# A change to a kernel

A Trainium2 kernel in Tile for eight cores. Each change is traced through the code before it is run; then its result is given, and at the end why.

## The inputs

From the reference program:

~~~python
D_MODEL = 2048
BATCH = 1
SEQ = 256
DEPTH = 2
NORM_EPS = 1e-6
MLSTM_HEADS = 8
MLSTM_DQK = D_MODEL // 16
MLSTM_DV = D_MODEL // 8
MLSTM_CHUNK = 64
SSD_D_INNER = D_MODEL
SSD_HEADDIM = 64
SSD_HEADS = SSD_D_INNER // SSD_HEADDIM
SSD_STATE = 128
SSD_GROUPS = 8
SSD_CONV = 4
SSD_CHUNK = 128
ATTN_HEADS = 16
ATTN_HEAD_DIM = D_MODEL // ATTN_HEADS
MOBA_BLOCK = 256
MOBA_TOPK = 3
MOBA_Q_CHUNK = 16
ROPE_THETA = 10000.0
D_FF = (8 * D_MODEL + 3 * 256 - 1) // (3 * 256) * 256
MLSTM_QK_W = MLSTM_HEADS * MLSTM_DQK
MLSTM_V_W = MLSTM_HEADS * MLSTM_DV
SSD_BC_W = SSD_GROUPS * SSD_STATE
SSD_XBC_W = SSD_D_INNER + 2 * SSD_BC_W
IN_SPLITS = (MLSTM_QK_W, MLSTM_QK_W, MLSTM_V_W, MLSTM_V_W, MLSTM_HEADS, MLSTM_HEADS,
             SSD_D_INNER, SSD_XBC_W, SSD_HEADS)
IN_COLS = sum(IN_SPLITS)
MIX_W = MLSTM_V_W + SSD_D_INNER
kernel_name = 'hybrid_mlstm_ssd_moba_block'
~~~

The reference program's inputs, by name, type and shape, before any split over the cores:

~~~text
x: bfloat16 [1, 256, 2048]
l0_norm_mix: bfloat16 [2048]
l0_w_in: bfloat16 [2048, 12336]
l0_mlstm_gate_bias: bfloat16 [16]
l0_mlstm_norm: bfloat16 [2048]
l0_ssd_conv_w: bfloat16 [4, 4096]
l0_ssd_conv_b: bfloat16 [4096]
l0_ssd_dt_bias: bfloat16 [32]
l0_ssd_a_log: bfloat16 [32]
l0_ssd_d: bfloat16 [32]
l0_ssd_norm: bfloat16 [2048]
l0_w_out: bfloat16 [4096, 2048]
l0_norm_ffn: bfloat16 [2048]
l0_ffn_gate: bfloat16 [2048, 5632]
l0_ffn_up: bfloat16 [2048, 5632]
l0_ffn_down: bfloat16 [5632, 2048]
l1_norm_mix: bfloat16 [2048]
l1_w_qkv: bfloat16 [2048, 6144]
l1_w_o: bfloat16 [2048, 2048]
l1_norm_ffn: bfloat16 [2048]
l1_ffn_gate: bfloat16 [2048, 5632]
l1_ffn_up: bfloat16 [2048, 5632]
l1_ffn_down: bfloat16 [5632, 2048]
final_norm: bfloat16 [2048]
~~~

## The kernel

This version passes the check below. Parts that the changes do not touch are left out, as marked.

~~~python
import numpy as np
import concourse.tile as tile
from concourse import mybir, bass
BF = mybir.dt.bfloat16
F32 = mybir.dt.float32
H16 = mybir.dt.float16
ALU = mybir.AluOpType
AF = mybir.ActivationFunctionType
AX = mybir.AxisListType
A8 = ("core_a", "core_b", "hbm")
EPS = 1e-6
HS = 2.0 ** -5
NEG = -1.0e30
GROUPS = [list(range(8))]
def input_shard_spec():
    col = (None, A8)
    return {
# ... lines 18 to 27 left out
        "l1_w_o": col,
# ... lines 29 to 42 left out
def kernel(tc, ins, outs):
    nc = tc.nc
    V, S, P, T, SP = nc.vector, nc.scalar, nc.gpsimd, nc.tensor, nc.sync
    pid = SP.partition_id()
# ... lines 47 to 49 left out
    with (
        tc.manual_schedule(engines={ET.PE, ET.Pool, ET.SP, ET.DVE, ET.Activation}),
        tc.sbuf_pool(name="wts", bufs=1) as wp,
        tc.sbuf_pool(name="cst", bufs=1) as cp,
        tc.sbuf_pool(name="xch", bufs=1) as xp,
        tc.sbuf_pool(name="wk", bufs=1) as wk,
        tc.psum_pool(name="acc", bufs=4) as pacc,
        tc.psum_pool(name="sm", bufs=4) as psm,
    ):
        def acc(shape, dt=F32, name="acc"):
            return pacc.tile(shape, dt, tag="acc", name=name)
        def sm(shape, dt=F32, name="sm"):
            return psm.tile(shape, dt, tag="sm", name=name)
        ident = cp.tile([128, 128], BF, name="ident")
        tri = cp.tile([128, 256], BF, name="tri")
        maskp = cp.tile([128, 2, 128], F32, name="maskp")
        maskb = cp.tile([128, 128], BF, name="maskb")
        ones = cp.tile([128, 128], BF, name="ones")
        onesf = cp.tile([128, 128], F32, name="onesf")
        identf = cp.tile([128, 128], F32, name="identf")
        identh = cp.tile([128, 128], H16, name="identh")
        mhalf = cp.tile([128, 2], F32, name="mhalf")
        P.memset(ident[:], 0.0)
        P.affine_select(out=ident[:], in_=ident[:], compare_op=ALU.not_equal, fill=1.0,
                        base=0, pattern=[[-1, 128]], channel_multiplier=1)
        V.memset(ones[:], 1.0)
        V.memset(onesf[:], 1.0)
        V.memset(mhalf[:], -0.5)
# ... lines 78 to 85 stand in the diff
            while n > 0 and paced[n - 1][1] <= left:
# ... lines 87 to 95 stand in the diff
                ld(t[:, k:k + 4], src[:, k:k + 4], us)
        x = ins["x"]
        stg = xp.tile([128, 6, 2048], BF, name="stg", tag="hb")
        xn = [stg[:, 0], stg[:, 1]]
        sqj, sqj2 = stg[:, 2], stg[:, 3]
        xT = stg[:, 4:6].bitcast(H16).rearrange("p a (k t) -> p (a k) t", t=256)
        s0 = xp.tile([128, 8256], BF, name="s0", tag="mx")
        cdg = s0[:, 0:2048].rearrange("p (i f) -> p i f", i=16)
        wg = s0[:, 2048:2816].rearrange("p (k f) -> p k f", k=16)
        gst = wk.tile([48, 128], BF, name="gst")
        win = ins["l0_w_in"].rearrange("(k p) c -> p k c", p=128)
        cw = ins["l0_ssd_conv_w"]
        cb = ins["l0_ssd_conv_b"]
        xcut = (0, 512, 1280, 2048)
        for c0, c1 in zip(xcut, xcut[1:]):
            SP.dma_start(out=xn[0][:, c0:c1], in_=x[0, 0:128, c0:c1])
            S.dma_start(out=xn[1][:, c0:c1], in_=x[0, 128:256, c0:c1])
            if c0 == 0:
                SP.dma_start(out=gst[0:16, :], in_=ins["l0_norm_mix"].rearrange("(k p) -> k p", p=128))
        warm = wk.tile([128, 2], F32, name="warm")
        S.activation(warm[:], mhalf[:], AF.Exp)
# ... lines 117 to 127 left out
        def ld_in(w, c0, n, step):
            for k in range(0, 16, step):
                SP.dma_start(out=w[:, k:k + step], in_=win[:, k:k + step, bass.ds(pid * n + c0, n)])
        ld_in(wxs, 8208, 256, 4)
        SP.dma_start(out=brow[:, 0:16], in_=ins["l0_mlstm_gate_bias"][:].unsqueeze(0))
        SP.dma_start(out=brow[:, 16:48], in_=ins["l0_ssd_dt_bias"][:].unsqueeze(0))
        SP.dma_start(out=brow[:, 48:52], in_=ins["l0_ssd_a_log"][:].unsqueeze(0))
        SP.dma_start(out=brow[:, 52:56], in_=ins["l0_ssd_d"][:].unsqueeze(0))
# ... lines 136 to 140 left out
        for i, nm in enumerate(gains):
            SP.dma_start(out=gst[36 + 2 * i:38 + 2 * i, :], in_=ins[nm].rearrange("(i p) -> i p", p=128))
# ... lines 143 to 146 left out
        for b in range(2):
            SP.dma_start(out=xo[:, b, :], in_=x[0, b * 128:(b + 1) * 128, bass.ds(pid * 256, 256)])
        rope = cp.tile([128, 2, 256], H16, name="rope")
        SP.dma_start(out=rope[:].rearrange("p c t -> p (c t)"), in_=rope_dram[:, :])
        wout = wp.tile([128, 32, 256], BF, name="wout")
        wov = ins["l0_w_out"].rearrange("(k p) c -> p k c", p=128)
# ... lines 153 to 156 left out
        def load_gu(l, c):
            c0, c1 = CH[c]
            t = wp.tile([128, 2, 16, c1 - c0], BF, name=f"gu{c}", tag=f"gu{c}")
            for i, nm in enumerate(("gate", "up")):
                src = ins[f"l{l}_ffn_{nm}"].rearrange("(k p) c -> p k c", p=128)[:, :, c0:c1]
                step = 4 - 2 * c
                for k in range(0, 16, step):
                    ld(t[:, i, k:k + step], src[:, k:k + step], 0.8 - 0.1 * c)
            gu[l, c] = t
        def load_down(l):
            d = ins[f"l{l}_ffn_down"].rearrange("(r q) c -> r q c", r=8)
            wdn = [wp.tile([128, 8, 256], BF, name=f"wdn{j}", tag=f"d{j}") for j in range(5)]
            wdh = wp.tile([128, 4, 256], BF, name="wdh", tag="dh")
            for j in range(5):
                for r in range(0, 8, 4):
                    ld(wdn[j][:, r:r + 4], d[r:r + 4, j * 128:(j + 1) * 128, :].rearrange("r p c -> p r c"))
            for u in range(2):
                ld(wdh[u * 64:(u + 1) * 64, :, :],
                   d.rearrange("(q u) n c -> u n q c", u=2)[u, 640:704, :, :], 0.4)
            return wdn, wdh
        load_gu(0, 0)
        load_gu(0, 1)
        def rstd_col(out, ss, mult, eps):
            n = ss.shape[-1]
            V.tensor_scalar(out=out, in0=ss, scalar1=mult, scalar2=eps, op0=ALU.mult, op1=ALU.add)
            P.tensor_tensor(out=out, in0=out, in1=mhalf[:, 0:n], op=ALU.pow)
        def diag(col):
            dg = wk.tile([128, 128], F32, name="dg", tag="dg", bufs=2)
            V.tensor_scalar(out=dg[:], in0=identf[:], scalar1=col, scalar2=None, op0=ALU.mult)
            return dg
        def rep_row(out_ps, col):
            T.matmul(out_ps, lhsT=onesf[:], rhs=diag(col)[:], start=True, stop=True)
        def rep2(name, cols):
            ps = sm([128, 256], name=name)
# ... lines 191 to 202 stand in the diff
        dgs = [wk.tile([128, 128], BF, name=f"dgs{b}") for b in range(2)]
        def square_sums(i):
            c = slice(xcut[i], xcut[i + 1])
            S.activation(sqj[:, c], xn[0][:, c], AF.Square, accum_out=ssq[:, i, 0:1])
            V.scalar_tensor_tensor(out=sqj2[:, c], in0=xn[1][:, c], scalar=1.0, in1=xn[1][:, c],
                                   op0=ALU.mult, op1=ALU.mult, accum_out=ssq[:, i, 1:2])
        square_sums(0)
        ppid = P.partition_id()
        P.dma_start(out=gst[16:24, :], in_=cw[:, bass.ds(ppid * 256, 256)].rearrange("j (i p) -> j i p", p=128))
        P.dma_start(out=gst[24:28, :], in_=cw[:, bass.ds(ppid * 128 + 2048, 128)])
        P.dma_start(out=gst[28:32, :], in_=cw[:, bass.ds(ppid * 128 + 3072, 128)])
        P.dma_start(out=gst[32:34, :], in_=cb[bass.ds(ppid * 256, 256)].rearrange("(i p) -> i p", p=128))
        P.dma_start(out=gst[34:35, :], in_=cb[bass.ds(ppid * 128 + 2048, 128)].unsqueeze(0))
        P.dma_start(out=gst[35:36, :], in_=cb[bass.ds(ppid * 128 + 3072, 128)].unsqueeze(0))
        rstd_col(sc0[:], ssq[:, 0, :], 1.0 / xcut[1], EPS)
        P.memset(tri[:], 1.0)
        P.affine_select(out=tri[:, 0:128], in_=tri[:, 0:128], compare_op=ALU.is_ge, fill=0.0,
                        base=0, pattern=[[1, 128]], channel_multiplier=-1)
        P.memset(maskp[:], 0.0)
        P.affine_select(out=maskp[:], in_=maskp[:], compare_op=ALU.is_ge, fill=NEG,
# ... lines 223 to 230 left out
        for b in range(2):
            V.tensor_tensor(out=dgs[b][:], in0=ident[:], in1=sc0b[:, b:b + 1].to_broadcast([128, 128]), op=ALU.mult)
        gp = sm([128, 48], BF, name="gp")
# ... lines 234 to 247 left out
        gps = [acc([128, 48], name=f"ps_g{b}") for b in range(2)]
# ... lines 249 to 251 left out
        for k in range(16):
            pt = (acc if k % 3 == 2 else sm)([128, 256], name="pt")
            for b in range(2):
                T.matmul(pt[:, b * 128:(b + 1) * 128], lhsT=xn[b][:, k * 128:(k + 1) * 128], rhs=dgs[b][:], start=True, stop=True)
            if k % 2 == 0:
                S.activation(xT[:, k, :], pt[:], AF.Copy, scale=gmix[:, k:k + 1])
            else:
                V.tensor_scalar(out=xT[:, k, :], in0=pt[:], scalar1=gmix[:, k:k + 1], scalar2=None, op0=ALU.mult)
# ... lines 260 to 271 left out
        bp = sm([128, 56], name="bp")
        T.matmul(bp[:], lhsT=ones[0:1, :], rhs=brow[:, 0:56], start=True, stop=True)
        V.tensor_copy(bsb[:], bp[:])
        V.tensor_tensor(out=rs0[:], in0=rs0[:], in1=rt0[:], op=ALU.mult)
# ... lines 276 to 280 left out
        def proj(w, c0, name, hooks=()):
            ps = acc([128, 256], name=name)
            for k in range(16):
                for n, f in hooks:
# ... lines 285 to 288 left out
        rr_dg = [diag(rs0[:, h:h + 1]) for h in range(2)]
        def rows_rr():
            ps = sm([128, 256], name="rrp")
            for h in range(2):
                T.matmul(ps[:, h * 128:(h + 1) * 128], lhsT=onesf[:], rhs=rr_dg[h][:], start=True, stop=True)
# ... lines 294 to 304 left out
        def gates():
# ... lines 306 to 311 left out
            V.tensor_scalar(out=yg[:, :, 0:1], in0=g48[:, :, bass.ds(vpid + 8, 1)], scalar1=-1.0, scalar2=None, op0=ALU.mult)
            V.tensor_copy(yg[:, :, 1:5], g48[:, :, bass.ds(vpid * 4 + 16, 4)])
# ... lines 314 to 319 left out
            V.tensor_copy(icol[:], g48[:, :, bass.ds(vpid, 1)].rearrange("p b o -> p (b o)"))
# ... lines 321 to 337 left out
        def conv_in(i, ps):
            xpads[i] = wk.tile([128, 260], H16, name="xpad", tag="xpad", bufs=2)
            V.memset(xpads[i][:, 0:3], 0.0)
            V.tensor_tensor(out=xpads[i][:, 3:259], in0=ps[:], in1=rr[:], op=ALU.mult)
        def conv(i):
            cps = sm([128, 256], name="cps")
            for j in range(4):
                T.matmul(cps[:], lhsT=cdg[:, i * 4 + j, :], rhs=xpads[i][:, j:j + 256], start=(j == 0), stop=(j == 3))
            th = wk.tile([128, 256], F32, name="th", tag="t256", bufs=6)
            ca = wk.tile([128, 256], F32, name="ca", tag="t256", bufs=6)
# ... lines 348 to 355 left out
        def cum_cols():
            ncp = sm([128, 2, 5], name="ncp")
# ... lines 358 to 365 left out
        def bc(i, b, r):
            return hl[i][:, b, r:r + 1].to_broadcast([128, 128])
        def cum_rows(ps, r, extra_i=False):
            ops = []
            for i in range(2):
                ops.append((ps[:, 0:256], bc(i, 0, r), tri[:, 0:256]))
            for i in range(2):
                ops.append((ps[:, 128:256], bc(i, 1, r), tri[:, 0:128]))
            if extra_i:
                for b in range(2):
                    for i in range(2):
                        ops.append((ps[:, b * 128:(b + 1) * 128], bc(i, b, 5), ident[:]))
            run(ops)
# ... lines 379 to 381 left out
        def decay(q, Q, col):
            em = wk.tile([128, 2, 128], F32, name="em", tag="t256", bufs=6)
# ... lines 384 to 387 left out
        def ssd_decay(r):
            rp = sm([128, 256], name="rp")
# ... lines 390 to 392 left out
        def mlstm_decay():
            ap_ = sm([128, 256], name="ap_")
# ... lines 395 to 401 left out
            junk = wk.tile([128, 128], F32, name="junk", tag="t256", bufs=6)
# ... lines 403 to 408 left out
        def z_out(j, ps):
            zz = wk.tile([128, 256], F32, name="zz", tag="t256", bufs=6)
            t1 = wk.tile([128, 256], F32, name="t1", tag="t256", bufs=6)
# ... lines 412 to 415 left out
        def ssd_x():
            for b in range(2):
                tp = sm([128, 256], H16, name="tp")
                for i in range(2):
                    T.transpose(tp[:, i * 128:(i + 1) * 128], cvo[:, i, b * 128:(b + 1) * 128], identh[:])
                V.tensor_tensor(out=xd[:, b, :].rearrange("p (r c) -> p r c", r=4), in0=tp[:].rearrange("p (r c) -> p r c", r=4),
                                in1=spl[:, b, 1:5].unsqueeze(2).to_broadcast([128, 4, 64]), op=ALU.mult)
        def ssd_g():
            cbp = sm([128, 384], name="cbp")
# ... lines 425 to 430 left out
        qT = wk.tile([128, 256], H16, name="qT", tag="pe", bufs=2)
        kT = wk.tile([128, 256], H16, name="kT", tag="pe", bufs=2)
        def mlstm_g():
            qkp = sm([128, 384], name="qkp")
# ... lines 435 to 439 left out
        sqy = wk.tile([128, 2, 256], H16, name="sqy", tag="sq", bufs=2)
        def ssd_y():
            yp = acc([128, 2, 256], name="yp")
# ... lines 443 to 454 left out
        def sq_sums(sq, name):
            ps = sm([128, 2], name=name)
# ... lines 457 to 466 left out
        sqm = wk.tile([128, 2, 256], H16, name="sqm", tag="sq", bufs=2)
# ... lines 468 to 470 left out
        def y_out(cc):
# ... lines 472 to 475 left out
            inc = cc.remote_dma_broadcast_einops(mxy, yT[:].rearrange("p j t -> p (j t)"),
                                                 remote_sem=cc.sems[2], repeat="R p f -> S p R f")
            cc.wait_inc(cc.sems[2], inc, acquire=[mxy])
        def m_num():
            nump = acc([128, 2, 256], name="nump")
# ... lines 481 to 483 left out
            stp = sm([128, 4], name="stp")
# ... lines 485 to 498 left out
        def o_tanh(h, ps):
            t = slice(h * 128, (h + 1) * 128)
            t1 = wk.tile([128, 2, 128], F32, name="t1", tag="t256", bufs=6)
            V.tensor_tensor(out=t1[:], in0=ps[:], in1=rr[:, t].unsqueeze(1).to_broadcast([128, 2, 128]), op=ALU.mult)
            S.activation(t1[:], t1[:], AF.Tanh, scale=0.5)
            return t1
        def o_gate(h, t1):
            t = slice(h * 128, (h + 1) * 128)
            V.scalar_tensor_tensor(out=hq[:, :, t], in0=t1[:], scalar=1.0, in1=hq[:, :, t], op0=ALU.add, op1=ALU.mult)
        def m_out(dg):
            rmp = sm([128, 256], name="rmp")
            for h in range(2):
                t = slice(h * 128, (h + 1) * 128)
                T.matmul(rmp[:, t], lhsT=onesf[:], rhs=dg[h][:], start=True, stop=True)
            return rmp
        def m_send(cc, h, rmp):
            t = slice(h * 128, (h + 1) * 128)
            V.tensor_tensor(out=hm[:, h], in0=hq[:, :, t], in1=rmp[:, t].unsqueeze(1).to_broadcast([128, 2, 128]), op=ALU.mult)
            inc = cc.remote_dma_broadcast_einops(mxh[:, h], hm[:, h].rearrange("p j t -> p (j t)"),
                                                 remote_sem=cc.sems[h], repeat="R p f -> S p R f")
            cc.wait_inc(cc.sems[h], inc, acquire=[mxh[:, h]])
        def xres_in():
            for j in range(2):
                tp = sm([128, 256], BF, name="tp")
# ... lines 523 to 549 left out
        V.tensor_tensor(out=qT[:], in0=p[:], in1=rr[:], op=ALU.mult)
# ... lines 551 to 555 left out
        V.tensor_tensor(out=kT[:], in0=p[:], in1=rr[:], op=ALU.mult)
        down = {}
        def add_part(ps, mul=1.0):
            V.scalar_tensor_tensor(out=xres[:], in0=ps, scalar=mul, in1=xres[:], op0=ALU.mult, op1=ALU.add)
        def scaled(h, ps, out, gofs, mul=1.0):
            t = slice(h * 128, (h + 1) * 128)
            sq = wk.tile([128, 2, 128], BF, name="sqx", tag="sqx", bufs=2)
# ... lines 563 to 568 left out
        def put_sum(pay, sq, h):
            st = sm([128, 1], name="st")
            for o in range(2):
                T.matmul(st[:], lhsT=sq[:, o, :], rhs=ones[:, 0:1], start=(o == 0), stop=(o == 1))
            V.tensor_scalar(out=pay[:, 128:129], in0=st[:], scalar1=rsq[:, h:h + 1], scalar2=None, op0=ALU.mult)
        rsq = wk.tile([128, 2], F32, name="rsq")
        def set_rsq(h):
            V.scalar_tensor_tensor(out=rsq[:, h:h + 1], in0=rtcol[:, h:h + 1], scalar=1.0 / 256, in1=rtcol[:, h:h + 1],
                                   op0=ALU.mult, op1=ALU.mult)
        def rstd_gathered(rs, buf, h):
            e = wk.tile([128, 1], F32, name="e", tag="e", bufs=2)
            V.tensor_scalar(out=e[:], in0=rsq[:, h:h + 1], scalar1=256.0 * EPS, scalar2=None, op0=ALU.mult)
            V.reduce_sum(rs[:], buf[1][:, h, :, 128:129], axis=AX.XY)
            V.scalar_tensor_tensor(out=rs[:], in0=rs[:], scalar=1.0 / 8, in1=e[:], op0=ALU.mult, op1=ALU.add)
            P.tensor_tensor(out=rs[:], in0=rs[:], in1=mhalf[:, 0:1], op=ALU.pow)
        def finish_half(cc, sem, buf, h, ps, gofs, mul=1.0):
            pay = wk.tile([128, 129], F32, name="pay", tag="pay", bufs=2)
            sq = scaled(h, ps, pay[:].bitcast(H16), gofs, mul)
            def send():
                put_sum(pay, sq, h)
                inc = cc.remote_dma_broadcast_einops(buf[1][:, h], pay[:], remote_sem=sem, repeat="R p f -> S p R f")
                cc.wait_inc(sem, inc, acquire=[buf[1][:, h]])
            return send
        def stats_col(buf, h):
# ... lines 593 to 608 stand in the diff
                return buf[0][:, :, r, j * 128:(j + 1) * 128]
# ... lines 610 to 615 stand in the diff
                self.half = half[:, 0:2048].bitcast(BF).rearrange("p (k c) -> p k c", k=16)
                self.ps = {}
                self.rrf = wk.tile([128, 256], F32, name="rrf", tag="rr")
# ... lines 619 to 625 stand in the diff
                o = (j if j < 2 else j - 2) * 128
                t = slice(0, 256) if h is None else slice(h * 128, (h + 1) * 128)
                if j == 5:
                    lhs = [(ps[:, 0, t], lambda k: self.half[:, k, :])]
                else:
                    lhs = [(ps[:, wi, t], lambda k, wi=wi: w[:, wi, k, o:o + 128]) for wi in range(2)]
                for wi, (out, lt) in enumerate(lhs):
                    for k in range(16):
                        if wi == 0 and k == at and hook is not None:
                            hook()
                        T.matmul(out, lhsT=lt(k), rhs=xk(self.buf, k, h), start=(k == 0), stop=(k == 15))
            def out(self, cc, hb, j):
                n = 128 if j < 5 else 64
                ps, rrf = self.ps.pop(j), self.rrf
                gg = wk.tile([128, 256], F32, name="gg", tag="t256", bufs=6)
                th = wk.tile([128, 256], F32, name="thf", tag="t256", bufs=6)
                uu = wk.tile([128, 256], F32, name="uu", tag="t256", bufs=6)
                hh = wk.tile([128, 256], H16, name="hh", tag="hh", bufs=3)
                V.scalar_tensor_tensor(out=gg[0:n], in0=ps[0:n, 0, :], scalar=0.5, in1=rrf[0:n], op0=ALU.mult, op1=ALU.mult)
                S.activation(th[0:n], gg[0:n], AF.Tanh)
# ... lines 646 to 675 stand in the diff
                run([(ps[:, o, :], down[self.l][0][0][:, r, o * 128:(o + 1) * 128], self.hb[:, 0, r, :])
                     for o in range(2) for r in range(8)])
# ... lines 678 to 692 stand in the diff
        mxh = mx[:, 4096:8192].rearrange("p (h r f) -> p h r f", h=2, r=8)
        v_sb = wk.tile([128, 2, 256], H16, name="v_sb", tag="v")
        xg_ = xp.tile([128, 4128], H16, name="xg", tag="xg")
        xg = views(xg_[:])
        with tc.collective(replica_groups=GROUPS, shared_outs=[mx[:], xg_[:]], sems=5) as cc:
            for b in range(2):
                ps = acc([128, 256], name="ps_v")
                for k in range(16):
                    if (b, k) == (1, 6):
                        mlstm_g()
                    if (b, k) == (1, 0):
                        xres_in()
                        set_rsq(0)
                        set_rsq(1)
                    if (b, k) == (0, 15):
                        y_stats()
                    if (b, k) == (1, 14):
                        y_out(cc)
                    T.matmul(ps[:], lhsT=xT[:, k, b * 128:(b + 1) * 128], rhs=wv[:, k, :], start=(k == 0), stop=(k == 15))
                S.activation(v_sb[:, b, :], ps[:], AF.Copy, scale=rs0[:, b:b + 1])
            ops = []
            for h in range(2):
                ps = acc([128, 2, 128], name="p_o")
                ops.append(ps)
                for j in range(2):
                    for k in range(16):
                        if (h, j, k) == (0, 0, 4):
                            m_num()
                        if (h, j, k) == (0, 1, 6):
                            m_stats()
                        if (h, j, k) == (1, 0, 12):
                            rmp = m_out(dg)
                        T.matmul(ps[:, j, :], lhsT=wo_[:, k, j * 128:(j + 1) * 128], rhs=xT[:, k, h * 128:(h + 1) * 128],
                                 start=(k == 0), stop=(k == 15))
                if h == 0:
                    t1 = o_tanh(0, ps)
                    dg = [diag(rm[:, i:i + 1]) for i in range(2)]
                    o_gate(0, t1)
            m_send(cc, 0, rmp)
            o_gate(1, o_tanh(1, ps))
            m_send(cc, 1, rmp)
# ... lines 734 to 743 stand in the diff
                ps = acc([128, 2, 128], name="wo")
                ops = []
                for o in range(2):
                    for k in range(16):
                        r, j = divmod(k, 2)
                        ops.append((ps[:, o, :], wout[:, 16 + k, o * 128:(o + 1) * 128], mxy[:, r, j * 256 + h * 128:j * 256 + (h + 1) * 128]))
                for o in range(2):
                    for k in range(16):
                        r, j = divmod(k, 2)
                        ops.append((ps[:, o, :], wout[:, k, o * 128:(o + 1) * 128], mxh[:, h, r, j * 128:(j + 1) * 128]))
                run(ops, send, 15)
                send = finish_half(cc, cc.sems[3 + h], xg, h, ps, 40)
            f0 = Ffn(0, xg, xp.tile([128, 8256], H16, name="mx0", tag="mx"))
# ... lines 757 to 775 stand in the diff
                ps = acc([128, 128], name="p_qk")
                for k in range(16):
                    for n, f in hooks:
                        if n == hd * 16 + k:
                            f()
                    T.matmul(ps[:], lhsT=w[:, k, hd * 128:(hd + 1) * 128], rhs=xk(xg1, k, h), start=(k == 0), stop=(k == 15))
                qk_out(i, h, hd, ps)
        def qk_out(i, h, hd, ps):
            t = slice(h * 128, (h + 1) * 128)
            raw = wk.tile([128, 128], H16, name="raw", tag="t256", bufs=6)
            rot = wk.tile([128, 128], H16, name="rot", tag="t256", bufs=6)
            t1 = wk.tile([128, 128], H16, name="t1r", tag="t256", bufs=6)
            S.copy(raw[:], ps[:])
            tab = cs_ if i == 0 else rope
            V.tensor_tensor(out=t1[:], in0=raw[:], in1=tab[:, 0, t], op=ALU.mult)
            V.tensor_tensor(out=rot[0:64], in0=raw[64:128], in1=tab[64:128, 1, t], op=ALU.mult)
            V.tensor_tensor(out=rot[64:128], in0=raw[0:64], in1=tab[0:64, 1, t], op=ALU.mult)
            V.tensor_tensor(out=qk[:, i, hd, t], in0=t1[:], in1=rot[:], op=ALU.add)
        def v_mm(b, hooks=()):
            ps = acc([128, 256], name="p_va")
            for k in range(16):
                for n, f in hooks:
                    if n == k:
                        f()
                T.matmul(ps[:], lhsT=xk(xg1, k, b), rhs=wqkv[2][:, k, :], start=(k == 0), stop=(k == 15))
            S.activation(va[:, b, :], ps[:], AF.Copy, scale=cols[b][0][:])
        def scores(b, hd):
            n = 128 * (b + 1)
            if hd == 0:
                pe[b] = wk.tile([128, 2, 256], H16, name="pe", tag="pe", bufs=2)
                lsum[b] = [wk.tile([128, 1], F32, name=f"lc{i}", tag=f"lc{i}", bufs=2) for i in range(2)]
            sp_ = sm([128, 256], name="sp_")
            T.matmul(sp_[:, 0:n], lhsT=qk[:, 1, hd, b * 128:(b + 1) * 128], rhs=qk[:, 0, hd, 0:n], start=True, stop=False)
            T.matmul(sp_[:, b * 128:n], lhsT=ident[:], rhs=maskb[:], start=False, stop=True)
            mxc = wk.tile([128, 1], F32, name="mxc", tag="mxc", bufs=4)
            V.reduce_max(mxc[:], sp_[:, 0:n], axis=AX.X)
            V.tensor_scalar(out=mxc[:], in0=mxc[:], scalar1=qscale[b][:], scalar2=-1.0, op0=ALU.mult, op1=ALU.mult)
            S.activation(pe[b][:, hd, 0:n], sp_[:, 0:n], AF.Exp, scale=qscale[b][:], bias=mxc[:], accum_out=lsum[b][hd][:])
        def norm(b, hd):
            n, l = 128 * (b + 1), lsum[b][hd]
            V.reciprocal(l[:], l[:])
            V.tensor_scalar(out=pe[b][:, hd, 0:n], in0=pe[b][:, hd, 0:n], scalar1=l[:], scalar2=None, op0=ALU.mult)
        def probs_t(b):
            n = 128 * (b + 1)
            pt[b] = wk.tile([128, 2, 256], H16, name="pts", tag="sq", bufs=2)
            for hd in range(2):
                tp = sm([128, 256], H16, name="tpp")
                for s in range(b + 1):
                    T.transpose(tp[:, s * 128:(s + 1) * 128], pe[b][:, hd, s * 128:(s + 1) * 128], identh[:])
                V.tensor_copy(pt[b][:, hd, 0:n], tp[:, 0:n])
        def pv_send(b):
            ao = sm([128, 2, 128], name="ao")
            apay = wk.tile([128, 2, 128], H16, name="apay", tag="hh", bufs=3)
            for hd in range(2):
                for s in range(b + 1):
                    T.matmul(ao[:, hd, :], lhsT=va[:, s, hd * 128:(hd + 1) * 128], rhs=pt[b][:, hd, s * 128:(s + 1) * 128],
                             start=(s == 0), stop=(s == b))
            S.copy(apay[:], ao[:])
            inc = cc.remote_dma_broadcast_einops(at[:, b], apay[:].rearrange("p j t -> p (j t)"), remote_sem=cc.sems[b], repeat="R p f -> S p R f")
            cc.wait_inc(cc.sems[b], inc, acquire=[at[:, b]])
        def wo1_mm(h, hooks=()):
            ps = acc([128, 2, 128], name="wo1")
            run([(ps[:, o, :], wo1[:, k, o * 128:(o + 1) * 128], at[:, h, k // 2, (k % 2) * 128:(k % 2 + 1) * 128])
                 for o in range(2) for k in range(16)], hooks=hooks)
            sends[h] = finish_half(cc, cc.sems[2 + h], xg2, h, ps, 44)
        sends = {}
        xg1_ = xp.tile([128, 4128], H16, name="xg1", tag="xg")
# ... lines 843 to 854 stand in the diff
        at = mx1[:, 0:4096].rearrange("p (h r f) -> p h r f", h=2, r=8)
# ... lines 856 to 882 stand in the diff
        def finish_out(cc, h, ps, gofs, mul):
            pay = wk.tile([128, 129], F32, name="payo", tag="pay", bufs=2)
            xs_ = wk.tile([128, 256], H16, name="xs_", tag="xs_", bufs=2)
            sq = scaled(h, ps, xs_, gofs, mul)
            def send():
                put_sum(pay, sq, h)
                tp = sm([128, 256], H16, name="tpo")
                for o in range(2):
                    T.transpose(tp[:, o * 128:(o + 1) * 128], xs_[:, o * 128:(o + 1) * 128], identh[:])
                S.copy(pay[:].bitcast(H16)[:, 0:256], tp[:])
                inc = cc.remote_dma_broadcast_einops(fx[1][:, h], pay[:], remote_sem=cc.sems[h], repeat="R p f -> S p R f")
                cc.wait_inc(cc.sems[h], inc, acquire=[fx[1][:, h]])
            return send
# ... lines 896 to 902 stand in the diff
            ot = oth[:, h]
            V.tensor_scalar(out=ot[:, 0:6, :], in0=fx[0][:, h, 0:6, 0:256], scalar1=rs[:], scalar2=None, op0=ALU.mult)
            S.activation(ot[:, 6:8, :], fx[0][:, h, 6:8, 0:256], AF.Copy, scale=rs[:])
            for eng, c in ((SP, slice(0, 6)), (S, slice(6, 8))):
                eng.dma_start(out=outs[0][0, h * 128:(h + 1) * 128, c.start * 256:c.stop * 256],
                              in_=ot[:, c, :].rearrange("p r c -> p (r c)"))
~~~

## The check

Each version is built for the chip and then run in the instruction-level simulator with its race detector on. The run must end, and the outputs must be finite and agree with the reference within bounds. A version can fail by a data race, a semaphore race, a deadlock, NaN or inf, wrong values, a read of memory that it has not written, or a refusal by the build. The simulator fills memory that was never written with NaN and refuses most reads of bytes that still belong to an earlier tile. Tile gives a tile its slot at its first write; tiles of one tag take their slots in the order in which the code first writes them, while other ready work may be reordered; a deadlock over slots is found when the kernel is built. The race detector takes semaphore waits and drains, with what follows from them, as order. Queue order serves between TensorE's matmuls and transposes, except in the row-tile case below; on another engine it does not order a compute instruction's write after an earlier compute instruction's read, whatever the distance. It also counts as data races, when nothing orders them, two engines on one PSUM bank and 32-partition quadrant, reads included; two matmuls from different row tiles of one tiling mode into one bank and quadrant; and two Pool instructions in which different Q7 cores both read or both write the same 16 partitions, the cores being counted from each operand's start partition. A wait on an engine's compute instruction covers its earlier compute instructions. Most reads of SBUF or PSUM bytes last written under another tensor's name are refused, padding included.

## Change 1, to the kernel above

~~~diff
--- before.py
+++ after.py
@@ -78,8 +78,12 @@
         wps = acc([128, 512], name="wps")
         for _ in range(11):
             T.matmul(wps[:], lhsT=ones[:], rhs=ones[:].unsqueeze(1).to_broadcast([128, 4, 128]), start=True, stop=True)
+        def after(i, j):
+            tc.add_manual_dep(i.ins, j.ins.name, mybir.DependencyInfo(mybir.DependencyClass.Sync, mybir.DependencyReason.DATA),
+                              reason="pace")
         paced = []
         budget = 2.5
+        gate = []
         def ld(out, in_, us=0.8):
             i = SP.dma_start(out=out, in_=in_)
             left, n = budget - us, len(paced)
@@ -87,9 +91,9 @@
                 n -= 1
                 left -= paced[n][1]
             if n > 0:
-                tc.add_manual_dep(i.ins, paced[n - 1][0].ins.name,
-                                  mybir.DependencyInfo(mybir.DependencyClass.Sync, mybir.DependencyReason.DATA),
-                                  reason="pace")
+                after(i, paced[n - 1][0])
+            while gate:
+                after(i, gate.pop())
             paced.append((i, us))
         def ldk(t, src, us=0.8):
             for k in range(0, 16, 4):
@@ -191,12 +195,12 @@
             for b in range(2):
                 rep_row(ps[:, b * 128:(b + 1) * 128], cols[:, b:b + 1])
             return ps
-        def run(ops, hook=None, at=0, hooks=(), first=True, last=True):
+        def run(ops, hook=None, at=0, hooks=()):
             for n, (o, l, r) in enumerate(ops):
                 for i, f in ((at, hook),) + tuple(hooks):
                     if n == i and f is not None:
                         f()
-                T.matmul(o, lhsT=l, rhs=r, start=(first and n == 0), stop=(last and n == len(ops) - 1), skip_group_check=True)
+                T.matmul(o, lhsT=l, rhs=r, start=(n == 0), stop=(n == len(ops) - 1), skip_group_check=True)
         ssq = wk.tile([128, 3, 2], F32, name="ssq")
         sc0 = wk.tile([128, 2], F32, name="sc0")
         sc0b = wk.tile([128, 2], BF, name="sc0b")
@@ -593,16 +597,16 @@
             rs = wk.tile([128, 1], F32, name="rsx", tag=f"rsx{h}", bufs=2)
             rstd_gathered(rs, buf, h)
             return rs, diag(rs[:])
-        def stats_rows(h, rs, dg, first=None):
-            t = slice(h * 128, (h + 1) * 128)
+        def stats_rows(h, rs, dg):
             ps = sm([128, 128], name="rrh")
             T.matmul(ps[:], lhsT=onesf[:], rhs=dg[:], start=True, stop=True)
-            if first is not None:
-                first(ps)
+            new_scale(h, rs, ps)
+            return ps
+        def new_scale(h, rs, ps):
+            t = slice(h * 128, (h + 1) * 128)
             V.tensor_tensor(out=rtrow[:, t], in0=rtrow[:, t], in1=ps[:], op=ALU.mult)
             V.tensor_tensor(out=rtcol[:, h:h + 1], in0=rtcol[:, h:h + 1], in1=rs[:], op=ALU.mult)
             set_rsq(h)
-            return ps
         def xk(buf, k, h=None):
             r, j = divmod(k, 2)
             if h is None:
@@ -610,6 +614,7 @@
             return buf[0][:, h, r, j * 128:(j + 1) * 128]
         def views(flat):
             return [v.rearrange("p (h r f) -> p h r f", h=2, r=8) for v in (flat, flat.bitcast(F32))]
+        ORDER = (0, 1, 2, 3, 5, 4)
         class Ffn:
             def __init__(self, l, buf, half):
                 self.l, self.buf = l, buf
@@ -619,7 +624,7 @@
             def stats(self, h):
                 ps = stats_rows(h, *stats_col(self.buf, h))
                 S.copy(self.rrf[:, h * 128:(h + 1) * 128], ps[:])
-            def mm(self, j, h=None, hook=None, at=12):
+            def mm(self, j, h=None, hook=None, at=15):
                 if j not in self.ps:
                     self.ps[j] = acc([128, 2, 256], name="gu")
                 ps, w = self.ps[j], gu[self.l, j > 1]
@@ -646,30 +651,31 @@
                 up, ru = (ps[:, 1, :], rrf[:]) if j < 5 else (ps[64:128, 0, :], rrf[64:128])
                 V.scalar_tensor_tensor(out=uu[0:n], in0=up, scalar=HS, in1=ru, op0=ALU.mult, op1=ALU.mult)
                 V.scalar_tensor_tensor(out=gg[0:n], in0=th[0:n], scalar=1.0, in1=gg[0:n], op0=ALU.add, op1=ALU.mult)
-                V.tensor_tensor(out=hh[0:n], in0=gg[0:n], in1=uu[0:n], op=ALU.mult)
+                ready = V.tensor_tensor(out=hh[0:n], in0=gg[0:n], in1=uu[0:n], op=ALU.mult)
                 if n == 64:
                     S.copy(hh[64:128], hh[0:64])
                 inc = cc.remote_dma_broadcast_einops(hb[:, j], hh[:], remote_sem=cc.sems[j], repeat="R p f -> S p R f")
                 cc.wait_inc(cc.sems[j], inc, acquire=[hb[:, j]])
+                return ready
             def merge(self):
                 w = gu[self.l, 1]
                 for i in range(2):
                     V.tensor_copy(self.half[:, :, i * 64:(i + 1) * 64], w[:, i, :, 384:448])
-            def rest(self, early, load_next):
+            def rest(self, early, loads=None):
                 hb = xp.tile([128, 6, 8, 256], H16, name="hb", tag="hb")
                 self.mm(0, 1)
                 self.stats(1)
                 with tc.collective(replica_groups=GROUPS, shared_outs=[hb[:]], sems=6) as cc:
-                    for j in range(6):
+                    for j in ORDER:
                         if 0 < j < early:
                             self.mm(j, 1)
                         elif j >= early:
                             self.mm(j)
-                        self.out(cc, hb, j)
+                        ready = self.out(cc, hb, j)
                         if j == 2:
                             self.merge()
-                        if load_next and j in (1, 5):
-                            load_gu(self.l + 1, j // 5)
+                    if loads:
+                        loads(ready)
                 self.hb = hb
             def down_both(self):
                 ps = acc([128, 2, 256], name="dn")
@@ -678,15 +684,14 @@
                 add_part(ps[:], 1.0 / HS)
                 h5 = self.hb[64:128, 5].rearrange("p (q u) t -> p q u t", u=2)
                 V.tensor_copy(h5[:, :, 0, :], h5[:, :, 1, :])
-            def down_half(self, h, part=(0, 72), ps=None, hook=None):
+            def down_half(self, h, hook=None, at=15):
                 wdn, wdh = down[self.l]
                 hb, t = self.hb, slice(h * 128, (h + 1) * 128)
-                if ps is None:
-                    ps = acc([128, 2, 128], name="dnh")
+                ps = acc([128, 2, 128], name="dnh")
                 ops = [(ps[:, o, :], wdn[j][:, r, o * 128:(o + 1) * 128], hb[:, j, r, t])
                        for j in range(1, 5) for o in range(2) for r in range(8)]
-                ops += [(ps[:, o, :], wdh[:, q, o * 128:(o + 1) * 128], hb[:, 5, 2 * q, t]) for o in range(2) for q in range(4)]
-                run(ops[slice(*part)], hook, 15, first=part[0] == 0, last=part[1] == 72)
+                ops[48:48] = [(ps[:, o, :], wdh[:, q, o * 128:(o + 1) * 128], hb[:, 5, 2 * q, t]) for o in range(2) for q in range(4)]
+                run(ops, hook, at)
                 return ps
         mx = xp.tile([128, 8256], H16, name="mx", tag="mx")
         mxy = mx[:, 0:4096].rearrange("p (r f) -> p r f", r=8)
@@ -734,10 +739,14 @@
             down[0] = load_down(0)
             wqkv = [wp.tile([128, 16, 256], BF, name=f"wqkv{i}", tag=t) for i, t in enumerate(("wc", "wb", "wd"))]
             wqv = ins["l1_w_qkv"].rearrange("(k p) c -> p k c", p=128)
-            for i in (1, 0, 2):
-                ldk(wqkv[i], wqv[:, :, bass.ds(pid * 256 + i * 2048, 256)])
             wo1 = wp.tile([128, 16, 256], BF, name="wo1", tag="wa")
-            ldk(wo1, ins["l1_w_o"].rearrange("(k p) c -> p k c", p=128))
+            def loads1(ready):
+                gate.append(ready)
+                for i in (1, 0, 2):
+                    ldk(wqkv[i], wqv[:, :, bass.ds(pid * 256 + i * 2048, 256)])
+                ldk(wo1, ins["l1_w_o"].rearrange("(k p) c -> p k c", p=128))
+                load_gu(1, 0)
+                load_gu(1, 1)
             send = None
             for h in range(2):
                 t = slice(h * 128, (h + 1) * 128)
@@ -757,19 +766,22 @@
             f0.mm(0, 0, send)
         f0.mm(1, 0)
         f0.stats(0)
-        f0.rest(2, True)
+        f0.rest(2, loads1)
         cs_ = wk.tile([128, 2, 256], H16, name="cs_", tag="sz")
         qk = wk.tile([128, 2, 2, 256], H16, name="qk", tag="og")
         va = wk.tile([128, 2, 256], H16, name="va", tag="v")
         sc = float(128 ** -0.5)
-        qscale, cols, pe, pt, lsum = {}, {}, {}, {}, {}
+        qscale, cols, pe, pt, lsum, rowps = {}, {}, {}, {}, {}, {}
         def rope_rows(h):
             t = slice(h * 128, (h + 1) * 128)
-            rs, dg = cols[h]
+            ps = rowps[h] = sm([128, 128], name="rrh")
+            T.matmul(ps[:], lhsT=onesf[:], rhs=cols[h][1][:], start=True, stop=True)
+            V.tensor_tensor(out=cs_[:, :, t], in0=rope[:, :, t], in1=ps[:].unsqueeze(1).to_broadcast([128, 2, 128]), op=ALU.mult)
+        def rope_rest(h):
+            rs = cols[h][0]
             qscale[h] = wk.tile([128, 1], F32, name="qsc", tag="qsc", bufs=2)
             V.tensor_scalar(out=qscale[h][:], in0=rs[:], scalar1=sc, scalar2=None, op0=ALU.mult)
-            stats_rows(h, rs, dg, lambda ps: V.tensor_tensor(
-                out=cs_[:, :, t], in0=rope[:, :, t], in1=ps[:].unsqueeze(1).to_broadcast([128, 2, 128]), op=ALU.mult))
+            new_scale(h, rs, rowps[h])
         def qk_mm(i, h, hooks=()):
             w = wqkv[1 - i]
             for hd in range(2):
@@ -843,12 +855,10 @@
         xg1 = views(xg1_[:])
         with tc.collective(replica_groups=GROUPS, shared_outs=[xg1_[:]], sems=2) as cc:
             f0.down_both()
-            send = finish_half(cc, cc.sems[0], xg1, 0, f0.down_half(0), 42, 1.0 / HS)
-            ps = f0.down_half(1, (0, 44), hook=send)
+            sendA = finish_half(cc, cc.sems[0], xg1, 0, f0.down_half(0), 42, 1.0 / HS)
+            sendB = finish_half(cc, cc.sems[1], xg1, 1, f0.down_half(1, hook=sendA, at=22), 42, 1.0 / HS)
+            qk_mm(1, 0, [(22, sendB)])
             cols[0] = stats_col(xg1, 0)
-            qk_mm(1, 0)
-            send = finish_half(cc, cc.sems[1], xg1, 1, f0.down_half(1, (44, 72), ps), 42, 1.0 / HS)
-            qk_mm(0, 0, [(1, lambda: rope_rows(0)), (14, send)])
         budget = 2.2
         down[1] = load_down(1)
         mx1 = xp.tile([128, 8256], H16, name="mx1", tag="mx")
@@ -856,27 +866,31 @@
         xg2 = views(mx1[:, 4096:8224])
         with tc.collective(replica_groups=GROUPS, shared_outs=[at, mx1[:, 4096:8224]], sems=4) as cc:
             f1 = Ffn(1, xg2, mx1)
-            def exps(b):
-                return lambda: (scores(b, 0), scores(b, 1))
-            def norms(b):
-                return lambda: (norm(b, 0), norm(b, 1))
             def stats_b():
-                cols[1] = stats_col(xg1, 1)
-            v_mm(0, [(6, lambda: scores(0, 0)), (11, lambda: scores(0, 1))])
+                rs = wk.tile([128, 1], F32, name="rsx", tag="rsx1", bufs=2)
+                rstd_gathered(rs, xg1, 1)
+                norm(0, 0)
+                norm(0, 1)
+                cols[1] = rs, diag(rs[:])
+            def norm_b():
+                norm(1, 0)
+                norm(1, 1)
+            qk_mm(0, 0, [(12, lambda: rope_rows(0))])
+            rope_rest(0)
+            v_mm(0, [(3, lambda: scores(0, 0)), (9, lambda: scores(0, 1))])
             stats_b()
-            norm(0, 0)
-            norm(0, 1)
-            qk_mm(0, 1, [(10, lambda: rope_rows(1)), (14, lambda: probs_t(0)), (24, lambda: pv_send(0))])
+            qk_mm(0, 1, [(6, lambda: probs_t(0)), (9, lambda: rope_rows(1)), (13, lambda: pv_send(0))])
+            rope_rest(1)
             qk_mm(1, 1)
-            v_mm(1, [(5, lambda: scores(1, 0)), (9, lambda: wo1_mm(0, [(4, lambda: scores(1, 1)), (10, norms(1))])),
-                     (15, lambda: sends[0]())])
-            probs_t(1)
+            wo1_mm(0, [(2, lambda: scores(1, 0)), (16, lambda: scores(1, 1))])
+            v_mm(1, [(1, norm_b), (11, lambda: sends[0]()), (14, lambda: probs_t(1))])
             pv_send(1)
             f1.mm(0, 0)
+            f1.stats(0)
             wo1_mm(1)
             f1.mm(1, 0, hook=sends[1])
-        f1.stats(0)
-        f1.rest(2, False)
+            f1.mm(2, 0)
+        f1.rest(3)
         fx_ = xp.tile([128, 4128], H16, name="fx", tag="mx")
         fx = views(fx_[:])
         oth = xp.tile([128, 2, 8, 256], BF, name="oth", tag="xg")
@@ -896,7 +910,7 @@
         with tc.collective(replica_groups=GROUPS, shared_outs=[fx_[:]], sems=2) as cc:
             f1.down_both()
             send = finish_out(cc, 0, f1.down_half(0), 46, 1.0 / HS)
-            finish_out(cc, 1, f1.down_half(1, hook=send), 46, 1.0 / HS)()
+            finish_out(cc, 1, f1.down_half(1, hook=send, at=22), 46, 1.0 / HS)()
         for h in range(2):
             rs = wk.tile([128, 1], F32, name="rsf", tag="rsf", bufs=2)
             rstd_gathered(rs, fx, h)
~~~

### Trace

1. The diff in order.
   - `after` and `gate` are added. `ld` drains `gate` into Sync edges.
   - `run` loses `first`/`last`.
   - `stats_rows` is split into a matmul plus `new_scale`, touching `rtrow`, `rtcol`, `rsq`.
   - `ORDER = (0, 1, 2, 3, 5, 4)` drives `rest`. `mm`'s default `at` becomes 15. `out` returns its `hh` multiply. `loads(ready)` runs after the loop.
   - `down_half` becomes one run of 72 with the `hb[:, 5]` terms at index 48.
   - Loads into tags wc, wb, wd, wa, gu0, gu1 move into `loads1`.
   - `rope_rows` keeps an sm tile in `rowps`; `rope_rest` finishes.
   - The down/attention sequence is reordered; `f1.stats(0)` and `f1.mm(2, 0)` move into the collective, and `f1.rest(3)` follows.

2. Gate. `ready` comes from `V.tensor_tensor(out=hh[0:n], ...)` at j=4, the last trip. `loads1` appends it. The first `ldk` chunk calls `ld`, which issues the DMA, adds the pacing edge, pops the gate and adds an edge to an earlier Vector instruction. Could the SP queue stall for ever behind it? `ready` needs matmuls of j=4, which need gu[0,1]. That was loaded by `load_gu(0, 1)` far earlier on SP, and `load_down(0)` also precedes. No cycle. The argument direction, later instruction first, is the one the removed call used.

3. Moved tiles. `wqkv[i]` and `wo1` are created early and first written in `loads1`. Their first reads are `qk_mm(1, 0)` (wqkv[0]), `qk_mm(0, 0)` (wqkv[1]), `v_mm` (wqkv[2]) and `wo1_mm`, all later in the code. gu[1,0] and gu[1,1] are written in the same call, before `f1.mm`. The gu1 slot's old readers are `mm(2..5)` and `merge`, all before `loads`. No printed tile with these tags is first written between; the earlier holders of wa to wd are in left-out lines.

4. `rest` order. For f0, early=2: j=0 goes to `out`; j=1 does `mm(1, 1)`; j=2 does `mm(2)`, `out`, `merge`; j=3; j=5 reads `self.half`, written by `merge` after j=2; j=4 uses o=256, within `gu1`. Each j keeps its own `cc.sems[j]` and `hb[:, j]`, so a changed order cannot mix counts. For f1, early=3: `mm(1, 1)` and `mm(2, 1)` complete tiles begun with h=0. All six j get both halves.

5. Is f1's `half`, being `mx1[:, 0:2048]`, still needed as `at`? The last reads of `at` are in `wo1_mm(1)`, before `f1.rest`, and `merge` writes under the same tile. The halves do not overlap in use.

6. `down_half`. The list starts at 64 entries: j=1,2,3 occupy 0..47 and j=4 occupies 48..63. `ops[48:48]` inserts 8, giving 72. Only n=0 has start. `ps` is 1 KiB per partition, in one bank. Does o=1, whose first write is n=8, overwrite stale data? The Trainium skill's PSUM page says `first_mm` clears the has_written bits of the whole bank on the written quadrants, so n=8 finds clear bits and overwrites; later terms add. No other start enters that bank: `sendA` at n=22 writes an sm tile. The `hb[64:128, 5]` fold in `down_both` precedes every `hb[:, 5, 2 * q]` read.

7. First collective. `sendA` holds pay slot 0 and an sqx slot. `down_half(1)` fires it at 22 of 72. `finish_half` for h=1 takes the second slots (bufs=2). `qk_mm(1, 0, [(22, sendB)])` fires at hd=1, k=6. Its first matmul needs xg1 half 0 from all cores; every core issues that in `sendA`, before its own `qk_mm`. The hook is behind that wait, yet nothing before it needs half 1. So no cross-core cycle.

8. Scale state. Does any payload use a scale already advanced? `sendA` reads `rsq[:, 0:1]`; `cols[0] = stats_col(xg1, 0)` reads it too; `rope_rest(0)` advances it afterwards. `sendB` and `stats_b` read `rsq[:, 1:2]`; `rope_rest(1)` comes later. `sends[0]` and `sends[1]` come after each half's advance. `f1.stats(0)` advances only half 0, before `scaled(1, ...)`. The body of `scaled` is partly left out; its printed `t` slices by h.

9. Query/key. `rope_rows(0)` at n=12 of `qk_mm(0, 0)` writes `cs_` for half 0 before `qk_out` after n=15. `rope_rows(1)` at n=9 of `qk_mm(0, 1)` is likewise ahead. `qk_out` with i=1 uses `rope`, so `qk_mm(1, 0)` before any `cs_` is sound. `qscale[0]` is written in `rope_rest(0)` before `scores(0, 0)` in `v_mm(0)`; `qscale[1]` before `wo1_mm(0)`'s hook at 2. `scores(1, ...)` reads `qk[:, 0, hd, 0:256]`, complete after `qk_mm(0, 1)`, and `qk[:, 1]` half 1 after `qk_mm(1, 1)`.

10. Attention tail. `stats_b` places `norm(0, *)` between the Pool power and `diag`; `scores(0, *)` came in `v_mm(0)` at 3 and 9. `probs_t(0)` at 6 precedes `pv_send(0)` at 13; `va[:, 0]` was written at the end of `v_mm(0)`. `wo1_mm(0)` reads `at[:, 0]` after that send's wait. `norm_b` at 1 of `v_mm(1)` follows both `scores(1, *)`; `sends[0]` at 11 was set by `wo1_mm(0)`; `probs_t(1)` at 14 follows `norm_b`; `pv_send(1)` follows `va[:, 1]`.

11. Slots. sm, bufs=4: `rowps[1]` is held from n=9 to `rope_rest(1)`, with only `ao` between, and `ao` does not need it freed. acc, bufs=4: `f1.mm(0, 0)` holds one, `wo1_mm(1)` one, `f1.mm(1, 0)` one, `f1.mm(2, 0)` the fourth. The wo1 tile is read by `scaled`, issued before `mm(1, 0)`, so it frees. Three remain in `rest`; `out(0)`, `out(1)`, `out(2)` then free theirs, and `mm(3)` needs one. `dg` (bufs=2): cols[0]'s is read in `rope_rows(0)`, cols[1]'s in `rope_rows(1)`, before `f1.stats(0)` makes the next. rsx0: cols[0][0] is last read in `v_mm(0)`. No cycle appears.

12. `f1.stats(0)` now comes early. It reads xg2 half 0, as `f1.mm(0, 0)` does just before it, after `sends[0]`'s acquire. `S.copy` of `rrf` reads the same PSUM tile as `new_scale` on Vector, two engines in one bank; the order V then S within one tile is a dependence Tile draws. Incoming writes to xg2 half 1 touch other bytes than `f1.mm(2, 0)` reads. `sends[1]` exists when `hook=sends[1]` is evaluated.

13. The riskiest new access is `qk_mm(0, 0)` using `cs_` from a hook while `rowps[0]` lives on; `rope_rest(0)` straight after closes it. For slots it is `f1.mm(2, 0)` taking the fourth acc tile, closed by `scaled` reading the wo1 tile earlier. No printed line leads to a fault. Residual doubt lies in the unseen body of `scaled` and the earlier holders of wa to wd. The forecast is a pass.

Verdict before the run: it passes the check (chance of passing: 85 in 100).

### Result

The version passed the check.

## Why change 1 passed

A near version read memory that it had not written, or went out of bounds:

~~~text
concourse.bass_interp.WorkerFailure: Worker process crashed during simulation: 1 (exit code 1), 2 (exit code 1), 3 (exit code 1), 4 (exit code 1), 5 (exit code 1), 6 (exit code 1), 7 (exit code 1), 8 (exit code 1)
Worker 1 raised RuntimeError: Attempt to read data for sbuf tensor xg_782 (id: 109) accessed memory that's uninitialized
(The other workers' errors are in this exception's `raised`, and on stderr.)
~~~

From that version to this one:

~~~diff
--- before.py
+++ after.py
@@ -625,5 +625,5 @@
                 ps = stats_rows(h, *stats_col(self.buf, h))
                 S.copy(self.rrf[:, h * 128:(h + 1) * 128], ps[:])
-            def mm(self, j, h=None, hook=None, at=18):
+            def mm(self, j, h=None, hook=None, at=15):
                 if j not in self.ps:
                     self.ps[j] = acc([128, 2, 256], name="gu")
~~~

The near version breaks at the default `at` of `Ffn.mm`. Its hook runs only where `if wi == 0 and k == at and hook is not None:` is met, inside `for k in range(16)`, so k ends at 15. The passing version has `at=15`: the hook fires once, just before the last matmul of the first list. The old default of 12 also lay in range.

The near version differs only in `at=18`. No k equals 18, so the hook never runs and nothing complains. `f0.mm(0, 0, send)` passes no `at`, and its `send` is the half-1 closure from `finish_half(cc, cc.sems[3 + h], xg, h, ps, 40)`. Half 0 was still sent, because `run(ops, send, 15)` takes its index from its own argument.

With the same program on every core, nobody pushes `xg` half 1, and its `wait_inc`, inside the same closure, is never declared. That call executes no wait itself: it only announces a count for which this core's later accesses to the buffer in `acquire=` wait, so without it the reads of half 1 are held by nothing and run instead of hanging. `f0.rest` then reads that half in `self.mm(0, 1)` and `self.stats(1)`. The message names `xg_782` as uninitialized on worker 1, and all eight workers crashed; the message does not say which of those two reads came first.

`f1.mm(1, 0, hook=sends[1])` depends on the same default; its loss was not run to. The deciding rule comes from the code: a hook index must lie within its loop.

On a chip. No chip run of this version is shown, and a pass in the simulator leaves that open.

The trace in hindsight. The forecast was right, but the deciding check is missing. Step 1 notes "`mm`'s default `at` becomes 15", and no later step compares 15 with `range(16)` or follows `send` into `f0.mm(0, 0, send)`. Step 12 shows only that `sends[1]` exists, not that it fires.

Step 3 is false in "The gu1 slot's old readers are `mm(2..5)` and `merge`": `mm(5)` takes its weights from `self.half`, so the readers are `mm(2)` to `mm(4)` and `merge`. The gate on j=4, last in `ORDER`, still follows them.

Step 8 rested partly on the unseen body of `scaled`, step 3 on the unseen holders of wa to wd. The pass settles both doubts for the simulator.

To carry over. When a change alters the index at which a loop fires a hook that carries a send, check that the index lies inside that loop's range for every caller using the default, since a miss silently drops the send and its declared wait.
